# A change to a kernel

A Trainium2 kernel in Tile for eight cores. Each change is traced through the code before it is run; then its result is given, and at the end why.

## The inputs

From the reference program:

~~~python
D_MODEL = 1024
BATCH = 1
SEQ = 512
DEPTH = 2
N_MIXERS = 3
HEAD_DIM = 64
EPS = 1e-6
NEG_INF = -1e30
A_HEADS = D_MODEL // HEAD_DIM
A_WINDOWS = (128, 512, 2048)
A_DILATIONS = (1, 4, 16)
A_GROUPS = len(A_WINDOWS)
ROPE_THETA = 500000.0
ROPE_DIMS = HEAD_DIM // 4
B_CONV_WIDTH = 3
C_Q_HEADS = D_MODEL // HEAD_DIM
C_KV_HEADS = 4
C_THETA = 10000.0
Q_BLOCK = 128
GRID_W = 64
D_FF = 4 * D_MODEL
N_A = len(range(0, DEPTH, N_MIXERS))
N_B = len(range(1, DEPTH, N_MIXERS))
N_C = len(range(2, DEPTH, N_MIXERS))
kernel_name = "hybrid_dilated_conv_axial_gqa_encoder"
_drawn_inputs = setup_float32
def setup_float32(seed: int = 0) -> dict:
    key = jax.random.key(0)
    ks = jax.random.split(key, 20)
    D, Dh = D_MODEL, HEAD_DIM
    nrm = lambda k, shape, fan_in: jax.random.normal(k, shape, jnp.float32) * (fan_in ** -0.5)
    gain = lambda k, shape: 1.0 + 0.02 * jax.random.normal(k, shape, jnp.float32)
    c_cols = (C_Q_HEADS + 2 * C_KV_HEADS) * Dh
    return {
        "x": jax.random.normal(ks[0], (BATCH, SEQ, D), jnp.float32),
        "norm1": gain(ks[1], (DEPTH, D)),
        "norm2": gain(ks[2], (DEPTH, D)),
        "a_wqkv": nrm(ks[3], (N_A, D, A_GROUPS * 3 * D), D),
        "a_q_gain": gain(ks[4], (N_A, A_GROUPS, Dh)),
        "a_k_gain": gain(ks[5], (N_A, A_GROUPS, Dh)),
        "a_wo": nrm(ks[6], (N_A, D, D), D),
        "b_win": nrm(ks[7], (N_B, D, 3 * D), D),
        "b_conv": nrm(ks[8], (N_B, B_CONV_WIDTH, D), B_CONV_WIDTH),
        "b_wout": nrm(ks[9], (N_B, D, D), D),
        "c_wqkv": nrm(ks[10], (N_C, D, c_cols), D),
        "c_q_gain": gain(ks[11], (N_C, Dh)),
        "c_k_gain": gain(ks[12], (N_C, Dh)),
        "c_wo": nrm(ks[13], (N_C, D, D), D),
        "mlp_w1": nrm(ks[14], (DEPTH, D, D_FF), D),
        "mlp_w2": nrm(ks[15], (DEPTH, D_FF, D), D_FF),
    }
def setup_float32(seed=0):
    import zlib
    import numpy as np
    out = dict(_drawn_inputs(seed))
    spreads = {}
    factors = {'norm1': 2.676, 'a_q_gain': 8.0, 'a_k_gain': 8.0, 'norm2': 3.435}
    for name, (base, spread) in spreads.items():
        noise = np.random.default_rng([zlib.crc32(name.encode()), seed]).standard_normal(out[name].shape)
        drawn = base * np.exp(spread * noise) if base else spread * noise
        out[name] = __import__('jax').numpy.asarray(drawn.astype(out[name].dtype))
    for name, factor in factors.items():
        out[name] = (out[name] * factor).astype(out[name].dtype)
    return out
def setup_inputs():
    return {k: jnp.asarray(v).astype(jnp.bfloat16) for k, v in setup_float32(0).items()}
~~~

## The kernel

This version passes the check below.

~~~python
from contextlib import ExitStack
import numpy as np
import ml_dtypes
import concourse.bass as bass
from concourse import mybir
BF = mybir.dt.bfloat16
F16 = mybir.dt.float16
F32 = mybir.dt.float32
ACT = mybir.ActivationFunctionType
ALU = mybir.AluOpType
NEG = -1e30
EPS = 1e-6
D = 1024
T = 512
NR = 8
TO = 64
def input_shard_spec():
    ax = ("core_a", "core_b", "hbm")
    return {"mlp_w1": (None, None, ax), "mlp_w2": (None, ax, None), "b_conv": (None, None, ax)}
def _tables():
    p = np.arange(128)
    ident = np.eye(128)
    rot = np.zeros((128, 128))
    for h in range(2):
        for m in range(8):
            rot[64 * h + m + 8, 64 * h + m] = -1.0
            rot[64 * h + m, 64 * h + m + 8] = 1.0
    bones = (p[:, None] // 64 == p[None, :] // 64).astype(float)
    m1 = np.where(np.abs(p[:, None] - p[None, :]) <= 64, 0.0, NEG)
    m2 = np.where((p[:, None] - p[None, :]) % 4 == 0, 0.0, NEG)
    t = np.arange(512)
    ms = np.zeros((128, 4, 768))
    for j in range(4):
        ms[:, j, 0:512] = np.where(np.abs(4 * p[:, None] + j - t[None, :]) <= 64, 0.0, NEG)
        ms[:, j, 512:640] = m1
        ms[:, j, 640:768] = m2
    inv = 500000.0 ** (-np.arange(0, 16, 2, dtype=np.float32) / np.float32(16.0))
    ang = t.astype(np.float32)[:, None] * inv[None, :].astype(np.float32)
    cos, sin = np.cos(ang).T, np.sin(ang).T
    C = np.ones((128, 512))
    S = np.zeros((128, 512))
    for h in range(2):
        for q in range(2):
            C[64 * h + 8 * q: 64 * h + 8 * q + 8] = cos
            S[64 * h + 8 * q: 64 * h + 8 * q + 8] = sin
    bf = lambda z: np.ascontiguousarray(z).astype(ml_dtypes.bfloat16)
    return (bf(ident), bf(np.concatenate([rot, bones], 1)), bf(ms.reshape(128, 4 * 768)),
            np.ascontiguousarray(np.concatenate([C, S], 1)).astype(np.float16))
def kernel(tc, ins, outs):
    nc = tc.nc
    out = outs[0]
    x = ins["x"]
    idn_np, cb_np, ms_np, cf_np = _tables()
    idn_d = nc.inline_tensor(idn_np, name="idn_tab")
    cb_d = nc.inline_tensor(cb_np, name="cb_tab")
    ms_d = nc.inline_tensor(ms_np, name="ms_tab")
    cf_d = nc.inline_tensor(cf_np, name="cf_tab")
    pid = nc.sync.partition_id()
    G = [list(range(NR))]
    NP = 4
    DP = 8 // NP
    PE = mybir.EngineType.PE
    with ExitStack() as top:
        W = top.enter_context(tc.sbuf_pool(name="w", bufs=1))
        PM = top.enter_context(tc.psum_pool(name="pm", bufs=4))
        nc.scalar.preload_act_table_set("natural_log_exp_and_others")
        def sb(shape, dt, name):
            return W.tile(shape, dt, name=name)
        o_snd = sb([128, T], BF, "o_snd")
        o_rcv = sb([128, NR, TO], BF, "o_rcv")
        by_snd = sb([128, T], BF, "by_snd")
        by_rcv = sb([128, NR, TO], BF, "by_rcv")
        ag_snd = [[sb([128, DP * TO], BF, f"ags{k}{p}") for p in range(NP)] for k in range(3)]
        agr = [[sb([128, NR, DP * TO], BF, f"agr{k}{p}") for p in range(NP)] for k in range(2)]
        ag_rcv = [agr[0], agr[1], agr[0]]
        rs_snd = [[sb([128, NR, DP * TO], BF, f"rss{p}") for p in range(NP)]] * 2
        rs_rcv = [[sb([128, NR, DP * TO], BF, f"rsr{p}") for p in range(NP)]] * 2
        r2_snd = sb([128, TO], F32, "r2_snd")
        r2_rcv = sb([128, NR, TO], F32, "r2_rcv")
        f_snd = [sb([64, DP * 128], BF, f"f_snd{p}") for p in range(NP)]
        f_rcv = [sb([64, NR, DP * 128], BF, f"f_rcv{p}") for p in range(NP)]
        shared = [o_rcv[:], by_rcv[:], r2_rcv[:]] + [t_[:] for l in agr + rs_rcv[:1] + [f_rcv] for t_ in l]
        idn = sb([128, 128], BF, "idn")
        ident = idn[:]
        ones = sb([128, 128], BF, "ones")
        epsb = sb([128, 1], F32, "epsb")
        vecT = sb([128, 41], F32, "vecT")
        dcw = [sb([128, 128], BF, f"dcw{k}") for k in range(3)]
        zer = sb([128, T], BF, "zer")
        nc.vector.memset(epsb[:], EPS)
        nc.vector.memset(ones[:], 1.0)
        nc.vector.memset(zer[:], 0.0)
        xo = sb([64, D], BF, "xo")
        wo = sb([128, 8, D], BF, "wo")
        win = sb([128, 8, 3, 128], BF, "win")
        w1_0 = sb([128, 8, 512], BF, "w1_0")
        w2_0 = sb([128, 4, D], BF, "w2_0")
        with ExitStack() as st:
            cc = st.enter_context(tc.collective(replica_groups=G, shared_outs=shared, sems=3 + 6 * NP))
            st.enter_context(tc.manual_schedule(engines={PE}))
            sem_i = [0]
            def xsend(dst, src, wait, **kw):
                s = cc.sems[sem_i[0]]
                sem_i[0] += 1
                inc = cc.remote_dma_broadcast_einops(dst, src, remote_sem=s, **kw)
                cc.wait_inc(s, inc, acquire=[wait])
            def allgather(dst, src):
                xsend(dst[:], src[:], dst[:], repeat="R p f -> S p R f")
            def alltoall(dst, src):
                xsend(dst[:], src, dst[:], rearrange="R p S f -> S p R f")
            mm = nc.tensor.matmul
            A = ExitStack()
            AP_ = A.enter_context(tc.sbuf_pool(name="a", bufs=1))
            A2 = A.enter_context(tc.sbuf_pool(name="a2", bufs=2))
            P1 = ExitStack()
            PQ = P1.enter_context(tc.psum_pool(name="pq", bufs=4))
            A3 = A.enter_context(tc.sbuf_pool(name="a3", bufs=3))
            def sa(shape, dt, name):
                return AP_.tile(shape, dt, name=name)
            ld = nc.sync.dma_start
            wsrc = ins["a_wqkv"]
            vec = sa([41, 128], BF, "vec")
            vd = nc.gpsimd.dma_start
            xt = []
            for i in range(4):
                t_ = sa([128, D], BF, f"x{i}")
                ld(out=t_[:], in_=x[0, 128 * i:128 * i + 128, :])
                xt.append(t_)
                if i == 0:
                    ld(out=idn[:], in_=idn_d[:, :])
            vd(out=vec[0:16, :], in_=ins["norm1"].rearrange("l (k p) -> (l k) p", p=128))
            vd(out=vec[16:32, :], in_=ins["norm2"].rearrange("l (k p) -> (l k) p", p=128))
            for h in range(2):
                vd(out=vec[32:35, 64 * h:64 * h + 64], in_=ins["a_q_gain"][0])
                vd(out=vec[35:38, 64 * h:64 * h + 64], in_=ins["a_k_gain"][0])
            vd(out=vec[38:41, :], in_=ins["b_conv"][0])
            wq = {}
            def load_block(g, s):
                t_ = sa([128, 8, 128], BF, f"wq{g}{s}")
                off = (g * 3 + s) * 1024
                ld(out=t_[:], in_=wsrc[0, :, bass.ds(pid * 128 + off, 128)].rearrange("(k p) c -> p k c", p=128))
                wq[g, s] = t_
            load_block(0, 0)
            cf = sa([128, 1024], F16, "cf")
            ld(out=cf[:], in_=cf_d[:, :])
            cb = sa([128, 256], BF, "cb")
            ld(out=cb[:], in_=cb_d[:, :])
            for g, s in ((0, 1), (1, 0), (1, 1), (2, 0), (2, 1)):
                load_block(g, s)
            wv12 = sa([128, 8, 2, 128], BF, "wv12")
            for g in (1, 2):
                ld(out=wv12[:, :, g - 1, :], in_=wsrc[0, :, bass.ds(pid * 128 + (g * 3 + 2) * 1024, 128)]
                   .rearrange("(k p) c -> p k c", p=128))
            msk = sa([128, 4, 768], BF, "msk")
            ld(out=msk[:], in_=ms_d[:, :].rearrange("p (j c) -> p j c", j=4))
            load_block(0, 2)
            ld(out=xo[:], in_=x[0, bass.ds(pid * TO, TO), :])
            ld(out=wo[:], in_=ins["a_wo"][0].rearrange("(k p) c -> p k c", p=128))
            ld(out=w1_0[:], in_=ins["mlp_w1"][0].rearrange("(k p) c -> p k c", p=128))
            ld(out=w2_0[:], in_=ins["mlp_w2"][0].rearrange("(k p) c -> p k c", p=128))
            for s in range(3):
                ld(out=win[:, :, s, :], in_=ins["b_win"][0, :, bass.ds(pid * 128 + s * 1024, 128)]
                   .rearrange("(k p) c -> p k c", p=128))
            rot = cb[:, 0:128]
            bones = cb[:, 128:256]
            ropeC = cf[:, 0:512]
            ropeS = cf[:, 512:1024]
            wp = PM.tile([128, T], F32, name="mm")
            for _ in range(10):
                mm(wp[:], lhsT=ones[:], rhs=zer[:], start=True, stop=True)
            neg1 = sa([128, 1], F32, "neg1")
            nc.vector.memset(neg1[:], -1.0)
            vp = PM.tile([128, 64], BF, name="mm")
            nc.tensor.transpose(vp[:, 0:41], vec[:], idn[0:41, 0:41])
            nc.vector.tensor_copy(vecT[:], vp[:, 0:41])
            nc.vector.tensor_scalar(vecT[:, 32:35], vecT[:, 32:35], 0.125, None, op0=ALU.mult)
            ss = sa([128, 12], F32, "ss")
            rs0 = sa([128, 4], F32, "rs0")
            yT = [sa([128, T], F16, f"yT{k}") for k in range(8)]
            tps = [(PQ if k < 4 else PM).tile([128, T], F32, name="q" if k < 4 else "mm") for k in range(8)]
            for i in range(4):
                jk = A2.tile([128, D], BF, name="jk")
                nc.scalar.activation(jk[:, 0:512], xt[i][:, 0:512], ACT.Square, accum_out=ss[:, 3 * i:3 * i + 1])
                nc.vector.tensor_tensor_reduce(jk[:, 512:1024], xt[i][:, 512:1024], xt[i][:, 512:1024], 1.0, 0.0,
                                               ALU.mult, ALU.add, ss[:, 3 * i + 1:3 * i + 2])
                nc.vector.tensor_tensor(ss[:, 3 * i + 2:3 * i + 3], ss[:, 3 * i:3 * i + 1],
                                        ss[:, 3 * i + 1:3 * i + 2], op=ALU.add)
                nc.scalar.activation(rs0[:, i:i + 1], ss[:, 3 * i + 2:3 * i + 3], ACT.Ln, bias=epsb[:], scale=1.0 / D)
                nc.scalar.activation(rs0[:, i:i + 1], rs0[:, i:i + 1], ACT.Exp, scale=-0.5)
                dgx = sa([128, 128], F16, f"dgx{i}")
                nc.vector.tensor_scalar(dgx[:], ident, rs0[:, i:i + 1], None, op0=ALU.mult)
                for k in range(8):
                    mm(tps[k][:, 128 * i:128 * i + 128], lhsT=xt[i][:, 128 * k:128 * k + 128], rhs=dgx[:],
                       start=True, stop=True)
            for k in range(8):
                if k % 2 == 0:
                    nc.vector.tensor_scalar(yT[k][:], tps[k][:], vecT[:, k:k + 1], None, op0=ALU.mult)
                else:
                    nc.scalar.activation(yT[k][:], tps[k][:], ACT.Copy, scale=vecT[:, k:k + 1])
            rg, Cg = [], []
            for b in range(6):
                c = 32 + b // 2 + 3 * (b % 2)
                a = sa([128, T], F16, f"Cg{b}")
                nc.vector.tensor_scalar(a[:], ropeC, vecT[:, c:c + 1], None, op0=ALU.mult)
                r = sa([128, 128], BF, f"rg{b}")
                nc.vector.tensor_scalar(r[:], rot, vecT[:, c:c + 1], None, op0=ALU.mult)
                Cg.append(a)
                rg.append(r)
            for k in range(3):
                nc.gpsimd.tensor_scalar(dcw[k][:], ident, vecT[:, 38 + k:39 + k], None, op0=ALU.mult)
            qk, ps_, sq_, a1_, a2_ = {}, {}, {}, {}, {}
            def stA(b):
                ps_[b] = PQ.tile([128, T], F32, name="q")[:]
                w = wq[b // 2, b % 2]
                for k in range(8):
                    mm(ps_[b], lhsT=w[:, k, :], rhs=yT[k][:], start=k == 0, stop=k == 7)
                sq_[b] = A2.tile([128, T], BF, name="sq")
                nc.scalar.activation(sq_[b][:], ps_[b], ACT.Square)
            def stB(b):
                pms = PM.tile([128, T], F32, name="mm")
                mm(pms[:], lhsT=bones, rhs=sq_[b][:], start=True, stop=True)
                lnm = A2.tile([128, T], F32, name="lnm")
                nc.scalar.activation(lnm[:], pms[:], ACT.Ln, bias=epsb[:], scale=1.0 / 64)
                rst = lnm
                nc.scalar.activation(rst[:], lnm[:], ACT.Exp, scale=-0.5)
                qn = A2.tile([128, T], F16, name="qn")
                nc.vector.tensor_tensor(qn[:], ps_[b], rst[:], op=ALU.mult)
                a2_[b] = A3.tile([128, T], F16, name="a2")
                nc.vector.tensor_tensor(a2_[b][:], qn[:], ropeS, op=ALU.mult)
                a1_[b] = A3.tile([128, T], F16, name="a1")
                nc.gpsimd.tensor_tensor(a1_[b][:], qn[:], Cg[b][:], op=ALU.mult)
            def stC(b):
                pf = PM.tile([128, T], F32, name="mm")
                mm(pf[:], lhsT=rg[b][:], rhs=a2_[b][:], start=True, stop=True)
                fin = sa([128, T], F16, f"qf{b}")
                if b == 1:
                    nc.vector.tensor_tensor(fin[:], pf[:], a1_[b][:], op=ALU.add)
                else:
                    nc.vector.tensor_tensor(fin[:].rearrange("p (j l) -> p j l", j=4),
                                            pf[:].rearrange("p (l j) -> p j l", j=4),
                                            a1_[b][:].rearrange("p (l j) -> p j l", j=4), op=ALU.add)
                qk[b // 2, b % 2] = fin
            v0, v12 = {}, {}
            def stV0(i):
                ps = PM.tile([128, T], F32, name="mm")
                for k in range(8):
                    mm(ps[:, 0:128], lhsT=yT[k][:, 128 * i:128 * i + 128], rhs=wq[0, 2][:, k, :],
                       start=k == 0, stop=k == 7)
                v0[i] = sa([128, 128], BF, f"v0_{i}")
                nc.scalar.activation(v0[i][:], ps[:, 0:128], ACT.Copy)
            def stV12(j):
                ps = PM.tile([128, T], F32, name="mm")
                for k in range(8):
                    mm(ps[:, 0:256], lhsT=yT[k][:].rearrange("p (l j) -> p j l", j=4)[:, j, :],
                       rhs=wv12[:, k, :, :], start=k == 0, stop=k == 7)
                v12[j] = sa([128, 2, 128], BF, f"v12_{j}")
                nc.scalar.activation(v12[j][:], ps[:, 0:256].rearrange("p (g c) -> p g c", g=2), ACT.Copy)
            P_, dg_ = {}, {}
            L0 = ((0, 48), (16, 64), (48, 64), (80, 48))
            OFF = (256, 304, 368, 432)
            def stS(t):
                j, h = t // 2, t % 2
                sp = PS.tile([128, 1024], F32, name="S")
                r = slice(64 * h, 64 * h + 64)
                mm(sp[:, 0:512], lhsT=qk[0, 0][r, 128 * j:128 * j + 128], rhs=qk[0, 1][r, :], start=True, stop=True)
                for g in (1, 2):
                    mm(sp[:, 384 + 128 * g:512 + 128 * g], lhsT=qk[g, 0][r, 128 * j:128 * j + 128],
                       rhs=qk[g, 1][r, 128 * j:128 * j + 128], start=True, stop=True)
                sm = A3.tile([128, 768], F32, name="sm")
                nmx = A3.tile([128, 1], F32, name="nmx")
                nc.vector.tensor_tensor_reduce(sm[:], sp[:, 0:768], msk[:, j, :], -1.0, 3.0e38,
                                               ALU.add, ALU.min, nmx[:])
                pr = A3.tile([128, 768], BF, name="pr")
                den = A3.tile([128, 1], F32, name="den")
                nc.scalar.activation(pr[:], sm[:], ACT.Exp, scale=-1.0, bias=nmx[:], accum_out=den[:])
                dg = A3.tile([128, 128], F16, name="dg")
                rd = A3.tile([128, 1], F32, name="rd")
                nc.gpsimd.tensor_tensor(rd[:], den[:], neg1[:], op=ALU.pow)
                nc.gpsimd.tensor_scalar(dg[:], ident, rd[:], None, op0=ALU.mult)
                P_[h, j], dg_[h, j] = pr, dg
            PT_ = {}
            def stT(t):
                j, h = t // 2, t % 2
                pt = PM.tile([128, T], F32, name="mm")
                pr, dg = P_[h, j], dg_[h, j]
                for g in (1, 2):
                    mm(pt[:, 128 * (g - 1):128 * g], lhsT=pr[:, 384 + 128 * g:512 + 128 * g], rhs=dg[:],
                       start=True, stop=True)
                for i in range(4):
                    l0, n = L0[i]
                    mm(pt[:, OFF[i]:OFF[i] + n], lhsT=pr[:, 128 * i:128 * i + 128], rhs=dg[:, l0:l0 + n],
                       start=True, stop=True)
                ps = sa([128, 480], BF, f"pts{t}")
                if t not in (2, 5):
                    nc.scalar.activation(ps[:], pt[:, 0:480], ACT.Copy)
                else:
                    nc.vector.tensor_copy(ps[:], pt[:, 0:480])
                PT_[h, j] = ps
            num = [None]
            def stPV(j):
                if num[0] is None:
                    num[0] = PM.tile([128, T], F32, name="mm")
                nm = num[0]
                for h in range(2):
                    po = slice(64 * h, 64 * h + 64)
                    pt = PT_[h, j]
                    for g in (1, 2):
                        mm(nm[po, 128 * j:128 * j + 128], lhsT=v12[j][:, g - 1, 64 * h:64 * h + 64],
                           rhs=pt[:, 128 * (g - 1):128 * g], start=g == 1, stop=False, skip_group_check=True)
                    for i in range(4):
                        l0, n = L0[i]
                        mm(nm[po, 128 * j + l0:128 * j + l0 + n], lhsT=v0[i][:, 64 * h:64 * h + 64],
                           rhs=pt[:, OFF[i]:OFF[i] + n], start=False, stop=i == 3, skip_group_check=True)
                nc.vector.tensor_copy(o_snd[:].rearrange("p (l j) -> p j l", j=4)[:, j, :],
                                      nm[:, 128 * j:128 * j + 128])
            stA(0); stA(1); stB(0); stA(2); stB(1); stA(3); stB(2); stC(0); stA(4); stB(3); stC(1)
            stA(5); stB(4); stC(2); stV12(0); stB(5); stC(3); stV12(1); stV12(2); stC(4); stV12(3); stV0(0); stC(5)
            P1.close()
            P1 = ExitStack()
            PS = P1.enter_context(tc.psum_pool(name="ps", bufs=2, reuse_waits="tile"))
            stS(0); stS(1); stV0(1); stV0(2); stS(2); stV0(3); stT(0); stS(3); stT(1); stS(4); stT(2); stPV(0)
            stS(5); stT(3); stS(6); stT(4); stPV(1); stS(7); stT(5)
            hres = sb([128, 8, TO], F32, "h0")
            xoT = PM.tile([128, 8, TO], BF, name="mm")
            for k in range(8):
                nc.tensor.transpose(xoT[:, k, :], xo[:, 128 * k:128 * k + 128], ident[0:64, 0:64])
            nc.scalar.activation(hres[:], xoT[:], ACT.Copy)
            stPV(2); stT(6); stT(7); stPV(3)
            P1.close()
            P1 = ExitStack()
            PR = P1.enter_context(tc.psum_pool(name="pr", bufs=4, reuse_waits="tile"))
            alltoall(o_rcv, o_snd[:].rearrange("p (s f) -> p s f", s=NR))
            A.close()
            B = ExitStack()
            BP = B.enter_context(tc.sbuf_pool(name="b", bufs=1, reuse_waits="tile"))
            B2 = B.enter_context(tc.sbuf_pool(name="b2", bufs=2, reuse_waits="tile"))
            def sc(shape, dt, name):
                return BP.tile(shape, dt, name=name)
            wout = sc([128, 8, D], BF, "wout")
            w1_1 = sc([128, 8, 512], BF, "w1_1")
            w2_1 = sc([128, 4, D], BF, "w2_1")
            def after(dma, ins_):
                tc.add_manual_dep(dma.ins, ins_.ins.name,
                                  mybir.DependencyInfo(mybir.DependencyClass.Sync, mybir.DependencyReason.DATA),
                                  reason="late weight load")
            def keep_warm(n):
                ps = PR.tile([128, T], F32, name="r")
                for _ in range(n):
                    mm(ps[:], lhsT=ones[:], rhs=zer[:], start=True, stop=True)
            def owner_proj(wt, rcv):
                res = []
                for p in range(NP):
                    ps = PR.tile([128, DP, TO], F32, name="r")
                    for n in range(DP):
                        for k in range(NR):
                            c = 128 * (DP * p + n)
                            mm(ps[:, n, :], lhsT=wt[:, k, c:c + 128], rhs=rcv[:, k, :],
                               start=k == 0, stop=k == NR - 1)
                    res.append(ps)
                return res
            def stats_sq(h_, p, sq):
                sl = slice(DP * p, DP * p + DP)
                nc.scalar.activation(sq[:, sl, :], h_[:, sl, :], ACT.Square)
            def stats(sq, nm, need_r=False):
                ps = PM.tile([128, TO], F32, name="mm")
                for k in range(8):
                    mm(ps[:], lhsT=ones[:], rhs=sq[:, k, :], start=k == 0, stop=k == 7)
                ln = sc([128, TO], F32, f"ln{nm}")
                nc.scalar.activation(ln[:], ps[:], ACT.Ln, bias=epsb[:], scale=1.0 / D)
                r2 = sc([128, TO], F32, f"r2{nm}")
                nc.scalar.activation(r2[:], ln[:], ACT.Exp, scale=-1.0)
                r1 = None
                if need_r:
                    r1 = sc([128, TO], F32, f"r1{nm}")
                    nc.scalar.activation(r1[:], ln[:], ACT.Exp, scale=-0.5)
                return r2, r1
            def gather_piece(h_, gcol, k_ag, p):
                g_ = vecT[:, gcol + DP * p:gcol + DP * p + DP].unsqueeze(2).broadcast_to([128, DP, TO])
                nc.vector.tensor_tensor(ag_snd[k_ag][p][:].rearrange("p (n t) -> p n t", t=TO),
                                        h_[:, DP * p:DP * p + DP, :], g_, op=ALU.mult)
                allgather(ag_rcv[k_ag][p], ag_snd[k_ag][p])
            def hmov(k_ag, k):
                return ag_rcv[k_ag][k // DP][:].rearrange("p r (n t) -> p r n t", t=TO)[:, :, k % DP, :]
            def mlp_up(w1, k_ag):
                pss = [PM.tile([128, T], F32, name="mm") for _ in range(4)]
                hid = []
                first = []
                for p in range(NP):
                    for f in range(4):
                        for k in range(DP * p, DP * p + DP):
                            first.append(mm(pss[f][:].rearrange("p (r t) -> p r t", r=NR),
                                            lhsT=w1[:, k, 128 * f:128 * f + 128], rhs=hmov(k_ag, k),
                                            start=k == 0, stop=k == 7))
                for f in range(4):
                    rl = B2.tile([128, T], BF, name="rl")
                    nc.scalar.activation(rl[:], pss[f][:], ACT.Relu)
                    hd = sc([128, T], BF, f"hid{k_ag}{f}")
                    nc.vector.tensor_tensor(hd[:], rl[:], rl[:], op=ALU.mult)
                    hid.append(hd)
                return hid, first[0]
            def down_mm(w2, hid, pss, n, fs):
                for f in fs:
                    mm(pss[n][:], lhsT=w2[:, f, 128 * n:128 * n + 128], rhs=hid[f][:],
                       start=f == 0, stop=f == 3)
            def down_out(l, pss, n):
                p = n // DP
                dst = rs_snd[l][p][:].rearrange("p r (n t) -> p r n t", t=TO)[:, :, n % DP, :]
                srcv = pss[n][:].rearrange("p (r t) -> p r t", r=NR)
                if n % 2 == 0:
                    nc.vector.tensor_copy(dst, srcv)
                else:
                    nc.scalar.activation(dst, srcv, ACT.Copy)
                if n % DP == DP - 1:
                    alltoall(rs_rcv[l][p], rs_snd[l][p][:])
            def mlp_down(l, w2, hid, after_n):
                pss = {}
                for n in (0, 1):
                    pss[n] = PR.tile([128, T], F32, name="r")
                    down_mm(w2, hid, pss, n, (0, 1, 2))
                for n in (0, 1):
                    down_mm(w2, hid, pss, n, (3,))
                    down_out(l, pss, n)
                for n in range(2, 8):
                    pss[n] = PR.tile([128, T], F32, name="r")
                    down_mm(w2, hid, pss, n, (0, 1, 2, 3))
                    down_out(l, pss, n)
                    for fn in after_n.get(n, ()):
                        fn()
            def rs_piece(l, p, h_, r2, hn):
                ps = PM.tile([128, DP, TO], F32, name="mm")
                for r in range(NR):
                    mm(ps[:].rearrange("p n t -> p (n t)"), lhsT=ident, rhs=rs_rcv[l][p][:, r, :],
                       start=r == 0, stop=r == NR - 1)
                sl = slice(DP * p, DP * p + DP)
                tmp = B2.tile([128, DP, TO], F32, name="rsc")
                nc.vector.tensor_tensor(tmp[:], ps[:], r2[:].unsqueeze(1).broadcast_to([128, DP, TO]), op=ALU.mult)
                nc.vector.tensor_tensor(hn[:, sl, :], tmp[:], h_[:, sl, :], op=ALU.add)
            keep_warm(5)
            ps = owner_proj(wo, o_rcv)
            h1 = sc([128, 8, TO], F32, "h1")
            sq1 = sc([128, 8, TO], BF, "sq1")
            for p in range(NP):
                sl = slice(DP * p, DP * p + DP)
                nc.vector.tensor_tensor(h1[:, sl, :], ps[p][:], hres[:, sl, :], op=ALU.add)
                gather_piece(h1, 16, 0, p)
                stats_sq(h1, p, sq1)
            hid, gate = mlp_up(w1_0, 0)
            after(ld(out=wout[:], in_=ins["b_wout"][0].rearrange("(k p) c -> p k c", p=128)), gate)
            after(ld(out=w1_1[:], in_=ins["mlp_w1"][1].rearrange("(k p) c -> p k c", p=128)), gate)
            r2a = []
            h2 = sc([128, 8, TO], F32, "h2")
            sq2 = sc([128, 8, TO], BF, "sq2")
            def tail0(p):
                rs_piece(0, p, h1, r2a[0], h2)
                gather_piece(h2, 8, 1, p)
                stats_sq(h2, p, sq2)
            mlp_down(0, w2_0, hid, {2: [lambda: r2a.append(stats(sq1, "a")[0])], 4: [lambda: tail0(0)],
                                    6: [lambda: tail0(1)]})
            pss = [PR.tile([128, T], F32, name="r") for _ in range(3)]
            def up3(p, which):
                for s in which:
                    for k in range(DP * p, DP * p + DP):
                        g_ = mm(pss[s][:].rearrange("p (r t) -> p r t", r=NR), lhsT=win[:, k, s, :],
                                rhs=hmov(1, k), start=k == 0, stop=k == 7)
                return g_
            tail0(2)
            up3(0, (1, 2))
            tail0(3)
            up3(1, (1, 2))
            r2b, r1b = stats(sq2, "b", need_r=True)
            nc.vector.tensor_copy(r2_snd[:], r2b[:])
            allgather(r2_rcv, r2_snd)
            gate = up3(2, (1, 2))
            up3(0, (0,))
            up3(1, (0,))
            up3(3, (1, 2))
            up3(2, (0,))
            up3(3, (0,))
            after(ld(out=w2_1[:], in_=ins["mlp_w2"][1].rearrange("(k p) c -> p k c", p=128)), gate)
            bS = sc([128, T], F32, "bS")
            cS = sc([128, T], F32, "cS")
            u = sc([128, T + 2], BF, "u")
            nc.gpsimd.memset(u[:], 0.0)
            nc.vector.tensor_tensor(cS[:], pss[1][:], r2_rcv[:].rearrange("p r t -> p (r t)"), op=ALU.mult)
            nc.vector.tensor_tensor(u[:, 1:T + 1], pss[2][:], cS[:], op=ALU.mult)
            nc.scalar.activation(bS[:], pss[0][:], ACT.Copy)
            yc = PM.tile([128, T], F32, name="mm")
            for k in range(3):
                mm(yc[:], lhsT=dcw[k][:], rhs=u[:, k:k + T], start=k == 0, stop=k == 2)
            nc.vector.tensor_tensor(by_snd[:], yc[:], bS[:], op=ALU.mult)
            alltoall(by_rcv, by_snd[:].rearrange("p (s f) -> p s f", s=NR))
            ps = owner_proj(wout, by_rcv)
            h3 = sc([128, 8, TO], F32, "h3")
            sq3 = sc([128, 8, TO], BF, "sq3")
            for p in range(NP):
                sl = slice(DP * p, DP * p + DP)
                t3 = B2.tile([128, DP, TO], F32, name="rsc")
                nc.vector.tensor_tensor(t3[:], ps[p][:], r1b[:].unsqueeze(1).broadcast_to([128, DP, TO]),
                                        op=ALU.mult)
                nc.vector.tensor_tensor(h3[:, sl, :], t3[:], h2[:, sl, :], op=ALU.add)
                gather_piece(h3, 24, 2, p)
                stats_sq(h3, p, sq3)
            hid, _ = mlp_up(w1_1, 2)
            r2c = []
            h4 = sc([128, 8, TO], BF, "h4")
            def tail1(p):
                rs_piece(1, p, h3, r2c[0], h4)
                fp = PM.tile([64, DP * 128], BF, name="mm")
                for n in range(DP):
                    nc.tensor.transpose(fp[:, 128 * n:128 * n + 128], h4[:, DP * p + n, :], ident)
                nc.vector.tensor_copy(f_snd[p][:], fp[:])
                allgather(f_rcv[p], f_snd[p])
                c0 = 128 * DP * p
                ld(out=out[0, :, c0:c0 + 128 * DP].rearrange("(r p) d -> p r d", p=TO), in_=f_rcv[p][:])
            mlp_down(1, w2_1, hid, {2: [lambda: r2c.append(stats(sq3, "c")[0])], 4: [lambda: tail1(0)],
                                    6: [lambda: tail1(1)]})
            tail1(2)
            tail1(3)
            B.close()
            P1.close()
~~~

## The check

Each version is built for the chip and then run in the instruction-level simulator with its race detector on. The run must end, and the outputs must be finite and agree with the reference within bounds. A version can fail by a data race, a semaphore race, a deadlock, NaN or inf, wrong values, a read of memory that it has not written, or a refusal by the build. The simulator fills memory that was never written with NaN and refuses most reads of bytes that still belong to an earlier tile. Tile gives a tile its slot at its first write; tiles of one tag take their slots in the order in which the code first writes them, while other ready work may be reordered; a deadlock over slots is found when the kernel is built.

## Change 1, to the kernel above

~~~diff
--- before.py
+++ after.py
@@ -120,7 +120,7 @@
             ld = nc.sync.dma_start
             wsrc = ins["a_wqkv"]
             vec = sa([41, 128], BF, "vec")
-            vd = nc.gpsimd.dma_start
+            vd = nc.scalar.dma_start
             xt = []
             for i in range(4):
                 t_ = sa([128, D], BF, f"x{i}")
@@ -129,11 +129,11 @@
                 if i == 0:
                     ld(out=idn[:], in_=idn_d[:, :])
             vd(out=vec[0:16, :], in_=ins["norm1"].rearrange("l (k p) -> (l k) p", p=128))
-            vd(out=vec[16:32, :], in_=ins["norm2"].rearrange("l (k p) -> (l k) p", p=128))
-            for h in range(2):
-                vd(out=vec[32:35, 64 * h:64 * h + 64], in_=ins["a_q_gain"][0])
-                vd(out=vec[35:38, 64 * h:64 * h + 64], in_=ins["a_k_gain"][0])
-            vd(out=vec[38:41, :], in_=ins["b_conv"][0])
+            for r_, nm in ((32, "a_q_gain"), (35, "a_k_gain")):
+                vd(out=vec[r_:r_ + 3, :].rearrange("g (h p) -> g h p", h=2),
+                   in_=ins[nm][0].unsqueeze(1).broadcast_to([3, 2, 64]))
+            nc.gpsimd.dma_start(out=vec[16:32, :], in_=ins["norm2"].rearrange("l (k p) -> (l k) p", p=128))
+            nc.gpsimd.dma_start(out=vec[38:41, :], in_=ins["b_conv"][0])
             wq = {}
             def load_block(g, s):
                 t_ = sa([128, 8, 128], BF, f"wq{g}{s}")
@@ -168,16 +168,11 @@
             wp = PM.tile([128, T], F32, name="mm")
             for _ in range(10):
                 mm(wp[:], lhsT=ones[:], rhs=zer[:], start=True, stop=True)
-            neg1 = sa([128, 1], F32, "neg1")
-            nc.vector.memset(neg1[:], -1.0)
-            vp = PM.tile([128, 64], BF, name="mm")
-            nc.tensor.transpose(vp[:, 0:41], vec[:], idn[0:41, 0:41])
-            nc.vector.tensor_copy(vecT[:], vp[:, 0:41])
-            nc.vector.tensor_scalar(vecT[:, 32:35], vecT[:, 32:35], 0.125, None, op0=ALU.mult)
             ss = sa([128, 12], F32, "ss")
             rs0 = sa([128, 4], F32, "rs0")
             yT = [sa([128, T], F16, f"yT{k}") for k in range(8)]
-            tps = [(PQ if k < 4 else PM).tile([128, T], F32, name="q" if k < 4 else "mm") for k in range(8)]
+            tps = [(PQ if k < 4 else PM).tile([128, T], F32, name="q" if k < 4 else "mm") for k in range(7)]
+            dgxs = []
             for i in range(4):
                 jk = A2.tile([128, D], BF, name="jk")
                 nc.scalar.activation(jk[:, 0:512], xt[i][:, 0:512], ACT.Square, accum_out=ss[:, 3 * i:3 * i + 1])
@@ -189,9 +184,18 @@
                 nc.scalar.activation(rs0[:, i:i + 1], rs0[:, i:i + 1], ACT.Exp, scale=-0.5)
                 dgx = sa([128, 128], F16, f"dgx{i}")
                 nc.vector.tensor_scalar(dgx[:], ident, rs0[:, i:i + 1], None, op0=ALU.mult)
-                for k in range(8):
+                if i == 2:
+                    vp = PM.tile([128, 64], BF, name="mm")
+                    nc.tensor.transpose(vp[:, 0:41], vec[:], idn[0:41, 0:41])
+                    nc.vector.tensor_copy(vecT[:], vp[:, 0:41])
+                    nc.vector.tensor_scalar(vecT[:, 32:35], vecT[:, 32:35], 0.125, None, op0=ALU.mult)
+                dgxs.append(dgx)
+                for k in range(7):
                     mm(tps[k][:, 128 * i:128 * i + 128], lhsT=xt[i][:, 128 * k:128 * k + 128], rhs=dgx[:],
                        start=True, stop=True)
+            tps.append(PM.tile([128, T], F32, name="mm"))
+            for i in range(4):
+                mm(tps[7][:, 128 * i:128 * i + 128], lhsT=xt[i][:, 896:1024], rhs=dgxs[i][:], start=True, stop=True)
             for k in range(8):
                 if k % 2 == 0:
                     nc.vector.tensor_scalar(yT[k][:], tps[k][:], vecT[:, k:k + 1], None, op0=ALU.mult)
@@ -275,8 +279,8 @@
                 nc.scalar.activation(pr[:], sm[:], ACT.Exp, scale=-1.0, bias=nmx[:], accum_out=den[:])
                 dg = A3.tile([128, 128], F16, name="dg")
                 rd = A3.tile([128, 1], F32, name="rd")
-                nc.gpsimd.tensor_tensor(rd[:], den[:], neg1[:], op=ALU.pow)
-                nc.gpsimd.tensor_scalar(dg[:], ident, rd[:], None, op0=ALU.mult)
+                nc.vector.reciprocal(rd[:], den[:])
+                nc.vector.tensor_scalar(dg[:], ident, rd[:], None, op0=ALU.mult)
                 P_[h, j], dg_[h, j] = pr, dg
             PT_ = {}
             def stT(t):
@@ -314,7 +318,7 @@
                 nc.vector.tensor_copy(o_snd[:].rearrange("p (l j) -> p j l", j=4)[:, j, :],
                                       nm[:, 128 * j:128 * j + 128])
             stA(0); stA(1); stB(0); stA(2); stB(1); stA(3); stB(2); stC(0); stA(4); stB(3); stC(1)
-            stA(5); stB(4); stC(2); stV12(0); stB(5); stC(3); stV12(1); stV12(2); stC(4); stV12(3); stV0(0); stC(5)
+            stA(5); stB(4); stC(2); stV12(0); stB(5); stC(3); stV12(1); stV12(2); stC(4); stV12(3); stC(5); stV0(0)
             P1.close()
             P1 = ExitStack()
             PS = P1.enter_context(tc.psum_pool(name="ps", bufs=2, reuse_waits="tile"))
@@ -406,7 +410,7 @@
                 p = n // DP
                 dst = rs_snd[l][p][:].rearrange("p r (n t) -> p r n t", t=TO)[:, :, n % DP, :]
                 srcv = pss[n][:].rearrange("p (r t) -> p r t", r=NR)
-                if n % 2 == 0:
+                if n in (0, 2, 6):
                     nc.vector.tensor_copy(dst, srcv)
                 else:
                     nc.scalar.activation(dst, srcv, ACT.Copy)
@@ -427,10 +431,16 @@
                     for fn in after_n.get(n, ()):
                         fn()
             def rs_piece(l, p, h_, r2, hn):
-                ps = PM.tile([128, DP, TO], F32, name="mm")
-                for r in range(NR):
-                    mm(ps[:].rearrange("p n t -> p (n t)"), lhsT=ident, rhs=rs_rcv[l][p][:, r, :],
-                       start=r == 0, stop=r == NR - 1)
+                if p < 2:
+                    ps = B2.tile([128, DP, TO], F32, name="rsum")
+                    nc.vector.tensor_reduce(ps[:].rearrange("p n t -> p (n t)"),
+                                            rs_rcv[l][p][:].rearrange("p r f -> p f r"),
+                                            mybir.AxisListType.X, ALU.add)
+                else:
+                    ps = PM.tile([128, DP, TO], F32, name="mm")
+                    for r in range(NR):
+                        mm(ps[:].rearrange("p n t -> p (n t)"), lhsT=ident, rhs=rs_rcv[l][p][:, r, :],
+                           start=r == 0, stop=r == NR - 1)
                 sl = slice(DP * p, DP * p + DP)
                 tmp = B2.tile([128, DP, TO], F32, name="rsc")
                 nc.vector.tensor_tensor(tmp[:], ps[:], r2[:].unsqueeze(1).broadcast_to([128, DP, TO]), op=ALU.mult)
@@ -505,6 +515,7 @@
             h4 = sc([128, 8, TO], BF, "h4")
             def tail1(p):
                 rs_piece(1, p, h3, r2c[0], h4)
+            def tail1b(p):
                 fp = PM.tile([64, DP * 128], BF, name="mm")
                 for n in range(DP):
                     nc.tensor.transpose(fp[:, 128 * n:128 * n + 128], h4[:, DP * p + n, :], ident)
@@ -512,9 +523,12 @@
                 allgather(f_rcv[p], f_snd[p])
                 c0 = 128 * DP * p
                 ld(out=out[0, :, c0:c0 + 128 * DP].rearrange("(r p) d -> p r d", p=TO), in_=f_rcv[p][:])
-            mlp_down(1, w2_1, hid, {2: [lambda: r2c.append(stats(sq3, "c")[0])], 4: [lambda: tail1(0)],
-                                    6: [lambda: tail1(1)]})
+            mlp_down(1, w2_1, hid, {2: [lambda: r2c.append(stats(sq3, "c")[0])], 3: [lambda: tail1(0)],
+                                    5: [lambda: tail1b(0), lambda: tail1(1)]})
+            tail1b(1)
             tail1(2)
+            tail1b(2)
             tail1(3)
+            tail1b(3)
             B.close()
             P1.close()
~~~

### Trace

1. Hunks in order.
 - `vd` becomes `nc.scalar.dma_start`; the gain rows 32:38 of `vec` load with two broadcast DMAs; rows 16:32 and 38:41 stay on `nc.gpsimd`.
 - `neg1` goes. The `vec` transpose, the `vecT` copy and the 0.125 scale move into trip `i == 2`.
 - `tps` starts with 7 tiles; `tps[7]` (tag "mm" of PM) is made after the loop and fed from `dgxs`.
 - `rd` and `dg` move from GpSimd `pow` to `nc.vector`.
 - `stC(5)` and `stV0(0)` swap.
 - `down_out` sends n = 4 through ScalarE.
 - `rs_piece` for p < 2 reduces on VectorE into a new SBUF tag "rsum", in both layers.
 - `tail1` is split into `tail1` and `tail1b`, with new call places.

2. `vec` loads. Do all 41 rows get written? norm1 fills 0:16, norm2 16:32, `r_ = 32` fills 32:35, `r_ = 35` fills 35:38, and b_conv, sharded to [1,3,128], fills 38:41. Destination `vec[32:35, :]` as "g (h p) -> g h p" is [3,2,64], with partitions in dim 0 only. The source [3,64] becomes [3,1,64] and then [3,2,64] with step 0. The Trainium skill's DMA page lets a source repeat; only a destination may not name an element twice. bf16 goes to bf16, so no cast is asked of the ACT queue. Both halves of each row hold the gain, as the old `h` loop left them.

3. PM slots in the prologue, 4 banks. First writes: `wp` slot 0; in trip i = 0 `tps[4]`, `tps[5]`, `tps[6]` take slots 1, 2, 3. In trip 2 `vp` needs a slot: `wp` has only PE writes and no reader, so slot 0 is free. After the loop `tps[7]` needs a slot: it waits until `nc.vector.tensor_copy(vecT[:], vp[:, 0:41])` has read `vp`. Can that copy wait on a later PE instruction? It needs only the transpose, which stands ahead of `tps[7]` in PE order and waits on `vec` and `idn` DMAs. No cycle. PQ holds `tps[0..3]` in its 4 banks; 4 + 4 = 8.

4. Contents of `tps`. k = 0..6 get four column blocks at 128*i in the loop. `tps[7]` gets i = 0..3 afterwards with `xt[i][:, 896:1024]`, which is 128*7 to 128*8, and `dgxs[i]`. The four `dgx{i}` have distinct names in a bufs=1 pool, so none is overwritten. All columns 0:512 are written before `yT[7]` reads.

5. Does anything read `vecT` before trip 2? Apart from the in-place 0.125 scale in trip 2 itself, the first readers are the `yT` lines, then `Cg`, `rg` and `dcw`, all later in the code. The 0.125 scale still precedes `Cg`. The odd count of 41 bf16 columns in the transpose touches the half word at column 41, inside the 64-wide `vp`, which nobody reads.

6. `nc.vector.reciprocal(rd[:], den[:])` is fp32 SBUF [128,1]; `den` is a softmax sum with its maximum term at 1, so it is not zero. The next VectorE instruction takes `rd` as a pointer scalar. The skill's vector page says that a DRAIN does not make this read safe and a semaphore is needed. `rd` is a tracked tile and the region is not a critical section, so the read-after-write edge carries a wait. `dg` is F16 from bf16 `ident`, the same form as `dgx`. `neg1` has no reader left.

7. `stC(5); stV0(0)`: both take a PM "mm" tile in turn, with readers on VectorE and ScalarE. `stC(5)` uses `a2_[5]` and `a1_[5]` from `stB(5)`, already issued. `stS(0)` comes after both, and `v0[0]` is first read in `stPV(0)`. PQ closes after its last reader is coded, and PS takes those banks with waits.

8. `down_out`: n = 0, 2, 6 on VectorE and 1, 3, 4, 5, 7 on ScalarE. Piece 2 (n = 4, 5) is written wholly by ScalarE before `alltoall`. Every n is written once; each source is its own bank.

9. `rs_piece`, p < 2. The input [128,8,128] is viewed as [128, f=128, r=8], steps 1 and 128 elements, partitions in dim 0. Reducing X leaves 128 values, matching `ps` as (n t) = 2*64. Output is fp32, so no low-precision accumulation arises. Order of n and t agrees with the sender's "(n t)" layout. The argument order (out, in, axis, op) rests on a signature not printed; the skill does not say, and nothing printed contradicts it. `ps` then enters `tensor_tensor` beside `r2`, both starting at partition 0, so the two-quadrant hang case is absent.

10. Is arrival ordered for a VectorE reader? `cc.wait_inc(s, inc, acquire=[wait])` names the whole `dst` tile, so the reduce depends on it. `r2_rcv` is already consumed on VectorE through the same mechanism in `cS`.

11. `rs_rcv` is one buffer for both layers. Could a peer's layer-1 write hit it while layer-0 reduction reads? The reduce feeds `h2`, then `gather_piece(h2, 8, 1, p)` sends; every peer needs that piece in `up3` before anything of layer 1, including its layer-1 `alltoall`. The chain passes through the data, whichever engine reads.

12. Layer-1 tail. n = 1: alltoall piece 0. n = 2: `r2c` appended. n = 3: alltoall piece 1, then `tail1(0)` reads `r2c[0]`, present. n = 5: alltoall piece 2, then `tail1b(0)`, `tail1(1)`. After n = 7: `tail1b(1)`, `tail1(2)`, `tail1b(2)`, `tail1(3)`, `tail1b(3)`. Each `tail1b(p)` follows its `tail1(p)`, all four once. Can PE hang in `tail1b(0)`? It waits for pieces sent at n = 1 on all cores, before n = 5. Piece 1 likewise is sent, at n = 3, before the PE needs it. Semaphores: 3 + 12 + 8 + 4 = 27 = `3 + 6 * NP`, in the same order on each core.

13. PM in the tail: `stats`, `fp0`, `fp1`, `ps2`, `fp2`, `ps3`, `fp3`. Four slots rotate, and each release needs only a VectorE or ScalarE reader of an earlier tile. "rsum" is two slots of 512 bytes, live with B, after A's roughly 100 KiB closed; the A phase only loses `neg1`.

14. Weighing: no fault follows from the printed lines. The riskiest access is the VectorE reduce of `rs_rcv`, closed by `cc.wait_inc(..., acquire=[wait])` for arrival and by the `gather_piece` chain for reuse. The residual risk is the builder's reading of the `tensor_reduce` call and the broadcast DMA. The version is expected to pass.

Verdict before the run: it passes the check (chance of passing: 88 in 100).

### Result

The version passed the check.

## Why change 1 passed

A near version deadlocked:

~~~text
concourse.bass_interp.DeadlockException: Deadlock detected!
Tile mm_292 (needed by I-293, InstMatmult from kernel.py::188) is waiting for a slot of tag 'mm' (without tag= or offset=, a tile's tag is its name) of pool 'pm' (bufs=4); all of that tag's slots are held by mm_248, mm_249, mm_250, mm_251.
If the tiles on a line above must be live at the same time, raise bufs= for their tag or give some of them another tag.
Core 0, ins I-294, InstTensorCopy from kernel.py::189 deadlocked waiting for instruction I-293, InstMatmult from kernel.py::188 to complete in instruction I-294
[cut]
~~~

From that version to this one:

~~~diff
--- before.py
+++ after.py
@@ -172,5 +172,6 @@
             rs0 = sa([128, 4], F32, "rs0")
             yT = [sa([128, T], F16, f"yT{k}") for k in range(8)]
-            tps = [(PQ if k < 4 else PM).tile([128, T], F32, name="q" if k < 4 else "mm") for k in range(8)]
+            tps = [(PQ if k < 4 else PM).tile([128, T], F32, name="q" if k < 4 else "mm") for k in range(7)]
+            dgxs = []
             for i in range(4):
                 jk = A2.tile([128, D], BF, name="jk")
@@ -189,7 +190,11 @@
                     nc.vector.tensor_copy(vecT[:], vp[:, 0:41])
                     nc.vector.tensor_scalar(vecT[:, 32:35], vecT[:, 32:35], 0.125, None, op0=ALU.mult)
-                for k in range(8):
+                dgxs.append(dgx)
+                for k in range(7):
                     mm(tps[k][:, 128 * i:128 * i + 128], lhsT=xt[i][:, 128 * k:128 * k + 128], rhs=dgx[:],
                        start=True, stop=True)
+            tps.append(PM.tile([128, T], F32, name="mm"))
+            for i in range(4):
+                mm(tps[7][:, 128 * i:128 * i + 128], lhsT=xt[i][:, 896:1024], rhs=dgxs[i][:], start=True, stop=True)
             for k in range(8):
                 if k % 2 == 0:
~~~

The change could most easily have broken at the `vp` tile, now first written in the middle of the norm loop. Pool PM has four slots for "mm". With `for k in range(7)`, only `tps[4]`, `tps[5]` and `tps[6]` take PM slots in trip 0. The fourth slot belongs to `wp`, which the warm-up matmuls write and nothing reads, so it comes free for `vp` at `i == 2`. After the `vecT` copy has read `vp`, `tps.append(PM.tile(...))` supplies the eighth tile.

The near version kept eight tiles, so four of them sat in PM. Its message says that mm_292 waits while mm_248 to mm_251 hold every slot. The hunk puts the `vecT` copy at line 189, the line of I-294, and that copy waits for I-293, the transpose that writes `vp`, so mm_292 is `vp`. The holders are `tps[4]` to `tps[7]`, the four PM tiles written before it that still await a reader. They are released only by the `yT` lines, which scale by `vecT[:, k:k + 1]`. `vecT` comes from the copy of `vp`, named as I-294 waiting for I-293. That closes the cycle.

The deciding rule, from the message and the stated slot rule: a tile gets its slot at its first write, and none is free while all four holders still await a reader that depends on it. The near version gives no program, so nothing reaches a chip. This version's run on a chip: not run.

The trace in hindsight. The forecast was right. Step 3 decided it: it counted `wp`, three `tps` tiles, `vp` and then `tps[7]` over four slots. Step 5 supplies the other half, that the `yT` lines read `vecT`, though the trace never joins the two into the cycle that an eighth early tile would cause. Recounted: 27 semaphores, 512 bytes per "rsum" slot and about 100 KiB for the A pools all hold. Step 9 rested on an unprinted `tensor_reduce` signature; the pass settles that the build accepts the call and that its values agree, and also that the broadcast DMAs are accepted.

To carry over. When a tile's first write moves between the first writes and the readers of other tiles of its tag, count the slots held there and check whether those readers need the moved tile's result.
